# A change to a kernel

A Trainium2 kernel in raw Bass. Each change is traced through the code before it is run; then its result is given, and at the end why.

## The inputs

From the reference program:

~~~python
D_MODEL = 1024
BATCH = 1
SEQ = 1024
DEPTH = 1
PLE_DIM = 256
EPS = 1e-6
GLA_HEADS = 4
GLA_DK = 64
GLA_DV = 128
GLA_RANK = 16
GLA_TAU = 16.0
GLA_CHUNK = 64
GLA_WIDTH = GLA_HEADS * GLA_DV
NSA_HEADS = 8
NSA_KV_HEADS = 2
NSA_GROUP = NSA_HEADS // NSA_KV_HEADS
NSA_DH = 64
NSA_WIDTH = NSA_HEADS * NSA_DH
NSA_KVW = NSA_KV_HEADS * NSA_DH
CMP_LEN = 32
CMP_STRIDE = 16
CMP_HIDDEN = 2 * NSA_DH
SLC_BLOCK = 64
SLC_TOPN = 16
WINDOW = 512
Q_BLOCK = 128
N_BRANCH = 3
ROPE_THETA = 500000.0
ROPE_DIM = NSA_DH // 4
MIX_WIDTH = GLA_WIDTH + NSA_WIDTH
SPLIT_SIZES = [
    GLA_HEADS * GLA_DK,
    GLA_HEADS * GLA_DK,
    GLA_WIDTH,
    GLA_RANK,
    GLA_WIDTH,
    NSA_WIDTH,
    NSA_KVW, NSA_KVW,
    NSA_KVW, NSA_KVW,
    NSA_KVW, NSA_KVW,
    NSA_HEADS * N_BRANCH,
    NSA_WIDTH,
]
IN_WIDTH = int(sum(SPLIT_SIZES))
SPLIT_POINTS = [int(v) for v in np.cumsum(SPLIT_SIZES)[:-1]]
kernel_name = "hymba_gla_nsa_sandwich_ple"
_drawn_inputs = setup_inputs
def setup_inputs(seed: int = 0) -> dict:
    key = jax.random.key(seed)
    ks = jax.random.split(key, 24)
    f32 = jnp.float32
    def nrm(k, shape, scale):
        return jax.random.normal(k, shape, f32) * scale
    def gain(k, shape):
        return 1.0 + 0.01 * jax.random.normal(k, shape, f32)
    L = DEPTH
    return {
        "x": nrm(ks[0], (BATCH, SEQ, D_MODEL), 1.0),
        "p": nrm(ks[1], (DEPTH, BATCH, SEQ, PLE_DIM), 1.0),
        "pre_norm": gain(ks[2], (L, D_MODEL)),
        "w_in": nrm(ks[3], (L, D_MODEL, IN_WIDTH), D_MODEL ** -0.5),
        "gla_a_up": nrm(ks[4], (L, GLA_RANK, GLA_HEADS * GLA_DK), GLA_RANK ** -0.5),
        "gla_a_bias": nrm(ks[5], (L, GLA_HEADS * GLA_DK), 0.1),
        "gla_out_norm": gain(ks[6], (L, GLA_DV)),
        "cmp_pos_k": nrm(ks[7], (L, CMP_LEN, NSA_DH), 0.02),
        "cmp_w1_k": nrm(ks[8], (L, CMP_LEN * NSA_DH, CMP_HIDDEN), (CMP_LEN * NSA_DH) ** -0.5),
        "cmp_w2_k": nrm(ks[9], (L, CMP_HIDDEN, NSA_DH), CMP_HIDDEN ** -0.5),
        "cmp_pos_v": nrm(ks[10], (L, CMP_LEN, NSA_DH), 0.02),
        "cmp_w1_v": nrm(ks[11], (L, CMP_LEN * NSA_DH, CMP_HIDDEN), (CMP_LEN * NSA_DH) ** -0.5),
        "cmp_w2_v": nrm(ks[12], (L, CMP_HIDDEN, NSA_DH), CMP_HIDDEN ** -0.5),
        "w_out": nrm(ks[13], (L, MIX_WIDTH, D_MODEL), MIX_WIDTH ** -0.5),
        "post_norm": gain(ks[14], (L, D_MODEL)),
        "ple_proj": nrm(ks[15], (L, PLE_DIM, D_MODEL), PLE_DIM ** -0.5),
        "ple_gate": nrm(ks[16], (L, D_MODEL, D_MODEL), D_MODEL ** -0.5),
        "ple_norm": gain(ks[17], (L, D_MODEL)),
    }
def setup_inputs(seed=0):
    import zlib
    import numpy as np
    out = dict(_drawn_inputs(seed))
    spreads = {}
    factors = {'pre_norm': 4.432,
     'gla_out_norm': 46.924,
     'cmp_pos_k': 90.107,
     'cmp_pos_v': 157.159,
     'post_norm': 124.55,
     'ple_norm': 200.0,
     'gla_a_bias': 2.776}
    for name, (base, spread) in spreads.items():
        noise = np.random.default_rng([zlib.crc32(name.encode()), seed]).standard_normal(out[name].shape)
        drawn = base * np.exp(spread * noise) if base else spread * noise
        out[name] = __import__('jax').numpy.asarray(drawn.astype(out[name].dtype))
    for name, factor in factors.items():
        out[name] = (out[name] * factor).astype(out[name].dtype)
    return out
~~~

## The kernel

This version passes the check below. Parts that the changes do not touch are left out, as marked.

~~~python
from contextlib import ExitStack
import numpy as np
import concourse.bass as bass
from concourse import mybir
F32 = mybir.dt.float32
F32R = mybir.dt.float32r
BF16 = mybir.dt.bfloat16
U16 = mybir.dt.uint16
U32 = mybir.dt.uint32
ALU = mybir.AluOpType
ACT = mybir.ActivationFunctionType
FREE = mybir.AxisListType.X
P = 128
SEQ, DM = 1024, 1024
NT = SEQ // P
KD = DM // P
# ... lines 17 to 20 left out
CLEN, CSTR = 32, 16
# ... lines 22 to 28 left out
GQ, GV_, GA, GZ_ = 0, 512, 1024, 1040
# ... lines 30 to 39 left out
def shape_constants():
# ... lines 41 to 47 left out
    end = np.arange(P, dtype=np.float32) * CSTR + CLEN - 1
    angc = (end[:, None] * inv.astype(np.float32)).astype(np.float32)
# ... lines 50 to 57 left out
    low = 0xF14A
    m = np.zeros((P, M_END), np.uint16)
    m[:, SEQ - P:SEQ] = np.where(k <= q, 0, low)
    m[:, M_WIN:M_WIN + P] = np.where(k > q, 0, low)
    m[:, M_WIN + (WT - 1) * P:M_WIN + WT * P] = np.where(k <= q, 0, low)
    i = np.arange(M_END - M_CMP)[None, :] - 7 * 8
    m[:, M_CMP:] = np.where(i * CSTR + CLEN - 1 <= q, 0, low)
# ... lines 65 to 76 left out
def build_program(nc, a):
# ... lines 78 to 105 left out
    GV = sb("gla_v", [P, NT, 512], F32, R3 + 16384)
    KSW = sb("rot_keys", [P, NT, 4, DH], F32, R4)
    AG = sb("gate_rank_T", [P, SEQ], F32, R4 + 8192)
# ... lines 109 to 141 left out
    GT = sm("gates", [P, NT, NH, 3])
# ... lines 143 to 149 left out
    SU = sm("exp_sum", [P, 4 * 48])
# ... lines 151 to 314 left out
    s_ob = sem("o_half_copied")
    s_oev = sem("o_read")
    s_nend = sem("nsa_tile_end")
# ... lines 318 to 345 left out
    def reader(c, b):
        name = chunks[c][0]
        if name in plain:
            return "A" if b % 2 == 0 else "D"
        return "A" if name in ("pgA", "pgB") else "D"
    order = [(c, b) for c in range(len(chunks)) for b in range(chunks[c][3])]
    read_count = {}
    n_read = {"A": 0, "D": 0}
# ... lines 354 to 357 left out
    def wait_read(eng, c, b):
        eng.wait_ge(s_eva if reader(c, b) == "A" else s_evd, read_count[c, b])
    def wait_chunk_read(eng, c):
        last = {reader(c, b): b for b in range(chunks[c][3])}
        for b in last.values():
            wait_read(eng, c, b)
# ... lines 364 to 370 left out
    for c, k in piece:
        used_count.append((used_count[-1] if used_count else 0) + (c > 0 and k < final_piece(c)))
    def wait_used(eng, i):
        c, k = piece[i]
        if k < final_piece(c):
            eng.wait_ge(s_wused, used_count[i])
        elif k == chunks[c][2] - 1:
            eng.wait_ge(s_bank, bank0[c + 1])
        else:
            eng.wait_ge(s_bank, bank0[c] + 4)
    def normed(t):
        return TMP[:, t]
    def w_hi(i):
        if i < KD:
            return AGH[:, i]
        late = i - (len(piece) - 2)
        return Wh[:, i % SPLIT] if late < 0 else WX[:, late, 0]
    def w_lo(i):
        if i < KD:
            return AGL[:, i]
        late = i - (len(piece) - 2)
        return Wl[:, i % SPLIT] if late < 0 else WX[:, late, 1]
    def w_in(i):
        return AGR[:, i] if i < KD else raw[:, i % RAW]
    def wait_loaded(eng, i):
        if i < KD:
            eng.wait_ge(s_ag[[lo <= i < hi for lo, hi in LOADS].index(True)], 48)
        else:
            eng.wait_ge(s_raw[i % RAW], 16 * ((i - KD) // RAW + 1))
    def turned_parts(u):
        lo, hi = GROUPS[min(u // 4, 2)]
        ks = [2 * (u % 4), 2 * (u % 4) + 1] if u < KD else [u - KD]
        return [(k, lo, hi, bank(3 + u % 5)[:, n * 256:n * 256 + (hi - lo) * P]) for n, k in enumerate(ks)]
    def halves(ap, z, first):
        v = ap.rearrange("p c (n z) -> p (c n) z", z=z)
        return v[:, :, 0:z // 2] if first else v[:, :, z // 2:z]
    def level_bank(lev, half, par):
        return 4 * (lev % 3 == 1 or lev == 6) + 2 * half + par
    qorder = ((3, 2, 1, 0, 4, 5, 6, 7), (7, 0, 6, 1, 5, 2, 4, 3))
    EARLY = 4
    TRING, ORING = 2, 2
    steps = [(kv, qt, br) for kv in range(NKV) for qt in qorder[kv] for br in range(3)]
    def head_column(g):
        return (g % 2 * 2 + g // 2) * P
    def span(qt, br):
        if br == 0:
            return 0, NCMP
        n = qt + 1 if br == 1 else min(qt + 1, WT)
        return (qt + 1 - n) * P, n * P
    units = []
    first_unit = []
    for s, (kv, qt, br) in enumerate(steps):
        first_unit.append(len(units))
        units += [(s, i) for i in range(-(-span(qt, br)[1] // P))]
    first_unit.append(len(units))
    scaler = ("P", "APAP", "VPAP")
    events, event_of = [], {}
    for s_, (kv_, qt_, br_) in enumerate(steps):
        for g_ in range(GRP if br_ else 1):
            event_of[s_, g_] = len(events)
            events.append((s_, g_))
    def masked_count(s, g):
        return sum(1 for t, h in events[:event_of[s, g] + 1] if steps[t][2])
    def turned_width(s):
        return GRP * P if steps[s][2] else 2 * P
    def compressed_count(s):
        return s // 3 + 1
    def bank_pair(s, g):
        return event_of[s, g] % 2 * 2
    def pair_freed(s, g):
        return events[event_of[s, g] - 2] if event_of[s, g] >= 2 else None
    def scores_at(s, g):
        nk = span(*steps[s][1:])[1]
        first = 128 if nk == 640 else 0
        b = bank_pair(s, g)
        return PSUM[:, b:b + 2].rearrange("p a b -> p (a b)")[:, first:first + nk], 512 - first
    def scaled_count(e, s):
        return sum(scaler[br].count(e) for _, _, br in steps[:s + 1])
    stacks = [("q", h, 0) for h in range(4)] + [("c", 0, 0)] + [("k", h, 0) for h in (0, 2, 1, 3)] \
        + [("q", 0, 1), ("k", 0, 1), ("q", 1, 1), ("k", 2, 1), ("q", 2, 1), ("k", 1, 1), ("q", 3, 1), ("k", 3, 1)]
    first_half, soon = 9, 13
    stack_bank = [4, 5, 0, 2, 4, 5, 4, 5, 4] + [5, 4, 5, 4] + [1, 3, 1, 3]
    stack_piece = {9: 1, 10: 1, 11: 3, 12: 3}
    gate_bank = {"nzA": (1, 3, 0, 2), "nzB": (6, 7, 1, 3)}
    WHOLE = 5
    def buffer_free(s):
        if s < 6:
            return 0
        late = EARLY <= s // 3 < EARLY + 2 and s % 3 == 1
        return first_unit[s - 5 + late]
    def stacks_needed(step):
        kv, qt, br = step
        if qt >= NT // 2:
            return len(stacks) if kv else soon
        last = [("q", 2 * kv + 1, 0), ("c", 0, 0) if br == 0 else ("k", (br - 1) * NKV + kv, 0)]
        return max(stacks.index(x) for x in last) + 1
    def attention_timeline():
# ... lines 468 to 503 stand in the diff
            freed = pair_freed(s, 0)
# ... lines 505 to 554 stand in the diff
            best = None
            for rank, kind in enumerate(kinds):
                if not queue[kind]:
                    continue
                op = kind, queue[kind][0]
                deps = [d for d in after[op] if d in ops]
# ... lines 561 to 568 stand in the diff
            eng, dur, _ = ops[op]
            free[eng] = end[op] = start + dur
            queue[op[0]].pop(0)
            line.append(op)
        return line
    timeline = attention_timeline()
    scaled = {"V": s_normd, "A": s_norma, "P": s_norm}
    def probs(s):
        kv, qt, br = steps[s]
        if br == 2 and s // 3 < EARLY:
            return PSL[:, (s // 3) % 2, :, 512:1024]
        return (PCM, PSL, PWN)[br][:, (s // 3) % 2]
    block = ctx.enter_context(nc.Block())
    @block.sync
    def _(sp):
        sp.dma_start(CT[:], a["consts"]).then_inc(s_const, 16)
        sp.dma_start(gpre[:], a["pre_norm"][0].rearrange("(k p) -> p k", p=P),
                     allow_slow_non_contiguous=True).then_inc(s_const, 16)
        def load_x(t):
            sp.dma_start(XN[:, t], a["x"][0, t * P:(t + 1) * P, :]).then_inc(s_x[t], 16)
        def load_rank_pieces(n):
            lo, hi = LOADS[n]
            rows, w = slice(lo * P, hi * P), a["w_in"][0]
            for at, col, size in ((0, NG_, 32), (32, GA, RANK), (48, NKC, 256)):
                sp.dma_start(AGR[:, lo:hi, at:at + size],
                             w[rows, col:col + size].rearrange("(k p) c -> p k c", p=P)).then_inc(s_ag[n], 16)
        def load_piece(i):
            c, k = piece[i]
            name = chunks[c][0]
            if i >= KD + RAW:
                sp.wait_ge(s_wlo, i - RAW + 1)
            dst, s_in = raw[:, i % RAW], s_raw[i % RAW]
            if name in wide:
                k, half = divmod(k, 2)
            rows = slice(k * P, (k + 1) * P)
            w = a["w_in"][0]
            if name[:2] in ("wo", "pg", "pp"):
                w = {"wo": a["w_out"], "pg": a["ple_gate"], "pp": a["ple_proj"]}[name[:2]][0]
                col = 512 * half
            else:
                col = {"gqk": GQ, "gv": GV_, "kv3": NKS, "nq": NQ_, "gz": GZ_, "nzA": NZ_, "nzB": NZ_}[name]
            sp.dma_start(dst, w[rows, col:col + 512]).then_inc(s_in, 16)
        load_x(0)
        load_x(1)
        for n in range(len(LOADS)):
            load_rank_pieces(n)
        for t in range(2, NT):
            load_x(t)
        sp.dma_start(GAU[32:32 + RANK, :], a["gla_a_up"][0]).then_inc(s_gau, 16)
        sp.dma_start(GBI[:], a["gla_a_bias"][0].rearrange("(c p) -> p c", p=P),
                     allow_slow_non_contiguous=True).then_inc(s_gau, 16)
        for i in range(KD, KD + RAW):
            load_piece(i)
        sp.wait_ge(s_wlo, KD)
        for n, (w1, w2, pe) in enumerate((("cmp_w1_k", "cmp_w2_k", "cmp_pos_k"),
                                          ("cmp_w1_v", "cmp_w2_v", "cmp_pos_v"))):
            for l in range(16):
                sp.dma_start(W1[:, n, l], a[w1][0, l * P:(l + 1) * P, :]).then_inc(s_small, 16)
            sp.dma_start(W2[:, n], a[w2][0]).then_inc(s_small, 16)
            sp.dma_start(PB[:, n], a[pe][0].rearrange("(l a) d -> (a d) l", a=2),
                         allow_slow_non_contiguous=True).then_inc(s_small, 16)
        sp.dma_start(GGN[:], a["gla_out_norm"][0].partition_broadcast(P)).then_inc(s_small, 16)
        for i in range(KD + RAW, piece0[cidx["woA"]]):
            load_piece(i)
            if i == piece0[cidx["gqk"]] + 6:
                sp.wait_ge(s_rt, 2)
                sp.dma_start(rrow, RT[0:1, :]).then_inc(s_rst, 16)
            if i == piece0[cidx["nzA"]] + 5:
                sp.wait_ge(s_o, NT)
                sp.wait_ge(s_rst, 16)
                sp.dma_start(RTZ[:], rrow[0].partition_broadcast(P)).then_inc(s_rtz, 16)
            if i == piece0[cidx["gv"]] + 4:
                sp.wait_ge(s_la, 4)
                sp.wait_ge(s_gtr, 1)
                sp.dma_start(GM[:], a["gla_masks"].rearrange("p (l j) -> p l j", j=P)).then_inc(s_gm, 16)
            if i == piece0[cidx["nzB"]] + 4:
                sp.wait_ge(s_qtr, 4)
                sp.dma_start(MK[:], a["masks"]).then_inc(s_mk, 16)
        sp.wait_ge(s_pv, len(units))
        for i in range(piece0[cidx["woA"]], len(piece)):
# ... lines 649 to 671 left out
    def _(pe):
# ... lines 673 to 693 left out
        def rank_up(half, ct):
            pe.matmul(bank(2 * half + ct), GAU[32:32 + RANK, ct * P:(ct + 1) * P],
                      AG[32:32 + RANK, half * 512:half * 512 + 512],
# ... lines 697 to 730 left out
        def project(name, tokens, ready=None, begin=0, first_order=None, between={}):
# ... lines 732 to 734 left out
            for k in range(kt):
# ... lines 736 to 741 left out
                for b in range(4 * col, 4 * col + 4) if name in wide else range(banks):
# ... lines 743 to 748 left out
                    if moving:
                        lo, hi = cuts[b if name in gate_bank else b // 2]
                        ts = slice(0, 512) if name in gate_bank else slice(b % 2 * 512, b % 2 * 512 + 512)
                        ops = ((wh[:, lo:hi], xh[:, ts]), (wh[:, lo:hi], xl[:, ts]), (wl[:, lo:hi], xh[:, ts]))
                        out = bank(gate_bank[name][b] if name in gate_bank else b)[0:hi - lo, :]
                    else:
                        t = place(c, b)[0] if name in wide else b
                        ts = slice(t * P, t * P + P)
                        ops = ((xh[:, ts], wh), (xh[:, ts], wl), (xl[:, ts], wh))
                        out = bank(b)
                    for n, (lhs, rhs) in enumerate(ops):
# ... lines 760 to 818 left out
        for t in range(NT):
            mm = pe.transpose(bank(6)[:, t * 24:t * 24 + 24], AG[0:24, t * P:(t + 1) * P], ident[0:24, 0:24])
# ... lines 821 to 879 left out
        for t in range(NT - 1):
# ... lines 881 to 886 left out
            for ct in range(2):
                mm = pe.matmul(bank(t)[:, ct * 256:ct * 256 + 256], KTN[:, t, ct * P:(ct + 1) * P],
                               GV[:, t, ct * 256:ct * 256 + 256], start=True, stop=True)
# ... lines 890 to 892 left out
        for t in range(NT):
# ... lines 894 to 896 left out
            for ct in range(2):
                for par in range(2):
                    h = 2 * ct + par
                    mm = pe.matmul(bank(t)[:, h * P:(h + 1) * P], ATT[:, t, h], GV[:, t, h * P:(h + 1) * P],
# ... lines 901 to 922 left out
        def gate_end(b):
            c = cidx["nzB"]
            out, cols = bank(gate_bank["nzB"][b]), slice(b * P, (b + 1) * P)
            for k in range(WHOLE, KD):
# ... lines 927 to 937 left out
        def stack_turn(u):
# ... lines 939 to 977 left out
        def scores(n):
            s, g = divmod(n, GRP)
            kv, qt, br = steps[s]
            k0, nk = span(qt, br)
# ... lines 982 to 986 left out
            for c0, c1 in ((0, min(cut, nk)), (cut, nk)):
# ... lines 988 to 993 left out
        def turn(u):
# ... lines 995 to 1013 left out
        def values(u):
# ... lines 1015 to 1035 left out
        for kind, n in timeline:
            if kind == "score":
                scores(n)
            elif kind == "cscore":
                compressed_scores(n)
            elif kind == "turn":
                turn(n)
            elif kind == "values":
                values(n)
            elif kind == "gate_mm":
                gate_piece(n)
            elif kind == "gate_end":
                gate_end(n)
            elif kind == "stack_turn":
                stack_turn(n)
# ... lines 1051 to 1107 left out
    def _(act):
# ... lines 1109 to 1122 left out
        def take_hi(u):
            act.wait_ge(s_xtr, u + 1)
            for k, lo, hi, ps in turned_parts(u):
                ins = act.activation(XTh[:, k, lo * P:hi * P], ps, ACT.Copy, scale=gpre[:, k:k + 1])
# ... lines 1127 to 1148 left out
        def squash_gates():
            wait_chunk_read(act, cidx["ag"])
            act.activation(AG[0:24], AG[0:24], ACT.Sigmoid).then_inc(s_agg, 1)
# ... lines 1152 to 1154 left out
        def read_out(c, banks=None):
            name = chunks[c][0]
            for b in banks or range(chunks[c][3]):
                ps, done = bank(b), bank0[c] + b + 1
                mine = reader(c, b) == "A"
                out = None
                if name in plain and mine:
                    act.wait_ge(s_bank, done)
                    scale = st[:, 2, b:b + 1] if name in ("gv", "nq") else 1.0
                    if name == "gv":
                        out = GV[:, b]
# ... lines 1166 to 1171 left out
                    act.activation(out, ps, ACT.Copy, scale=scale).then_inc(s_eva, 1)
                elif name == "kv3":
                    act.wait_ge(s_bank, done)
                    v = ps.rearrange("p (r w c) -> p r w c", r=2, w=2)
                    act.activation(KSW[:, b].rearrange("p (r c) d -> p r (c d)", r=2), v[:, :, 0], ACT.Copy,
                                   scale=st[:, 2, b:b + 1])
                    act.activation(VS[:, b, :, :, 0:DH], v[:, :, 1].rearrange("p r (c d) -> p r c d", c=2),
                                   ACT.Copy, scale=st[:, 2, b:b + 1]).then_inc(s_vhi, 1)
                elif name == "gz":
# ... lines 1181 to 1185 left out
                    act.activation(SG[:, b % 2], ps, ACT.Sigmoid, scale=st[:, 2, b:b + 1]).then_inc(s_sig, 1)
# ... lines 1187 to 1200 left out
        def softplus(n):
# ... lines 1202 to 1206 left out
            if n == 1:
                act.activation(GLS[:], GLS[:], ACT.Exp, scale=-1.0).then_inc(s_soft, 1)
            else:
                act.activation(GLS[:], GLS[:], ACT.Ln, bias=1.0).then_inc(s_sp, 1)
        def decay_exponents(lev):
            z, x = LEVELS[lev], XB[lev % 3]
            act.wait_ge(s_dec_d, lev + 1)
            act.activation(halves(x, z, True), halves(x, z, True), ACT.Exp, scale=-1.0 / 16)
            act.activation(halves(x, z, False), halves(x, z, False), ACT.Exp, scale=1.0 / 16).then_inc(s_dec_e, 1)
        def decays_from_start():
            act.wait_ge(s_lv, 10)
            act.activation(XB[1][:], GB[:], ACT.Exp, scale=1.0 / 16).then_inc(s_dec_t, 1)
            act.activation(GBL[:], GB[:].rearrange("p c (t j) -> p c t j", j=P)[:, :, :, P - 1], ACT.Exp,
                           scale=1.0 / 16)
        def decays_to_end():
            act.wait_ge(s_ddk, 1)
            act.activation(XB[2][:], XB[2][:], ACT.Exp, scale=1.0 / 16).then_inc(s_dec_t, 1)
# ... lines 1224 to 1229 left out
        def gla_outputs():
            for t in range(NT):
                act.wait_ge(s_o, t + 1)
                act.activation(GV[:, t], bank(t), ACT.Copy).then_inc(s_oge, 1)
        def gla_squares(t):
# ... lines 1235 to 1237 left out
            for h in range(GH):
                ins = act.activation(GSQ[:, h], GV[:, t, h * P:(h + 1) * P], ACT.Square,
                                     accum_out=GSS[:, 0, t * GH + h:t * GH + h + 1])
            ins.then_inc(s_og, 1)
        def split_chunk(name, between, start=0):
            c = cidx[name]
            for k in range(start, chunks[c][2]):
                split_hi(piece0[c] + k)
                for job in between.get(k, ()):
# ... lines 1247 to 1281 left out
        def stack_hi(u):
# ... lines 1283 to 1294 left out
        def exponent(n):
            s, g = divmod(n, GRP)
            kv, qt, br = steps[s]
            nk = span(qt, br)[1]
            act.wait_ge(s_ttr, masked_count(s, g))
            act.activation(probs(s)[:, g, 0:nk], probs(s)[:, g, 0:nk], ACT.Exp, bias=NM[:, n:n + 1],
                           scale=-1.0, accum_out=SU[:, n:n + 1]).then_inc(s_exp, 1)
        def compressed_exponent(s):
            act.wait_ge(s_csub, compressed_count(s))
            x = probs(s)[:, :, 0:NCMP]
            act.activation(x, x, ACT.Exp, scale=DH ** -0.5).then_inc(s_cexp, 1)
# ... lines 1306 to 1321 left out
        def scale_act(n):
            s, g = divmod(n, GRP)
            nk = span(*steps[s][1:])[1]
            act.wait_ge(s_rg, s + 1)
            x = probs(s)[:, g, 0:nk]
            act.activation(x, x, ACT.Copy, scale=RG[:, n:n + 1]).then_inc(s_norma, 1)
        for kind, n in timeline:
            if kind == "exponent":
                exponent(n)
            elif kind == "cexp":
# ... lines 1332 to 1334 left out
            elif kind == "high":
# ... lines 1336 to 1338 left out
            elif kind == "gate_hi":
                split_hi(piece0[cidx["nzB"]] + n)
            elif kind == "gate_sig":
                for b in range(4):
                    gate_sigmoid(1, b)
            elif kind == "stack_hi":
                stack_hi(n)
# ... lines 1346 to 1353 left out
        def output_work(name, between, start=0):
            c = cidx[name]
            for k in range(start, chunks[c][2]):
                split_hi(piece0[c] + k)
                for job in between.get(k, ()):
# ... lines 1359 to 1376 left out
        def split_nsa():
            act.wait_ge(s_nend, 2 * NT)
# ... lines 1379 to 1387 left out
        for t in range(4):
            for half in range(2):
# ... lines 1390 to 1393 left out
                act.activation(SQ[:, t % 2, cols], GATE[:, 4 + t, cols], ACT.Square, scale=DM ** -0.5,
                               accum_out=st2[:, half, 4 + t:5 + t]).then_inc(s_tss, 1)
    @block.gpsimd
    def _(pool):
# ... lines 1398 to 1447 left out
        def gates(s):
# ... lines 1449 to 1457 left out
        def scale_pool(n):
            s, g = divmod(n, GRP)
            nk = span(*steps[s][1:])[1]
            pool.wait_ge(s_rg, s + 1)
            pool.tensor_scalar(probs(s)[:, g, 0:nk], probs(s)[:, g, 0:nk], RG[:, n:n + 1], None,
                               ALU.mult).then_inc(s_norm, 1)
        for kind, n in timeline:
            if kind == "gate_lo":
                split_lo(piece0[cidx["nzB"]] + n)
            elif kind == "cmask":
                compressed_mask(n)
            elif kind == "csub":
                compressed_less_max(n)
            elif kind == "gates":
                gates(n)
            elif kind == "cscale":
# ... lines 1474 to 1502 left out
    def _(dve):
# ... lines 1504 to 1539 left out
        def read_out(c, banks=None):
            name = chunks[c][0]
            for b in banks or range(chunks[c][3]):
# ... lines 1543 to 1546 left out
                if name in plain:
                    dve.wait_ge(s_bank, done)
                    if name in ("gv", "nq"):
                        out = GV[:, b] if name == "gv" else NQ[:, b].rearrange("p h d -> p (h d)")
# ... lines 1551 to 1567 left out
                elif name == "ag":
# ... lines 1569 to 1572 left out
                    if m == 0:
                        dve.tensor_tensor(AG[0:48, cols], ps[0:48], RT[0:48, cols], ALU.mult).then_inc(s_evd, 1)
# ... lines 1575 to 1588 left out
        def rotate(x, cos, sin, n, tmp):
            x1, x2 = x[..., 0:ROT], x[..., ROT:2 * ROT]
            t1, t2 = tmp[0:n, 0], tmp[0:n, 1]
            sh = list(x1.shape)
# ... lines 1593 to 1751 left out
        for t in range(NT):
            dve.wait_ge(s_oge, t + 1)
            dve.wait_ge(s_gain, t + 1)
            dve.tensor_tensor(GZ[:, t], GZ[:, t], GV[:, t], ALU.mult).then_inc(s_gprod, 1)
# ... lines 1756 to 1767 left out
        def gate_mul(half, b):
            cols = slice(half * 512, half * 512 + 512)
            dve.wait_ge(s_sig, 8 + 4 * half + b + 1)
            dve.tensor_tensor(NZ[:, b, cols], NZ[:, b, cols], SG[:, b], ALU.mult).then_inc(s_zm, 1)
        gate_gla(0)
        gate_gla(1)
        for b in range(4):
            gate_z(0, b)
        def stack_lo(u):
            kind, h, half = stacks[u]
            dve.wait_ge(s_qhi, u + 1)
            cols, ps = slice(half * 512, half * 512 + 512), bank(stack_bank[u])
            if kind == "q":
                for par in range(2):
                    ins = dve.tensor_tensor(QS[64:128, 2 * h + par, cols], ps[64 * par:64 * par + 64],
                                            QS[0:64, 2 * h + par, cols].bitcast(F32), ALU.subtract)
            elif kind == "k":
                ins = dve.tensor_tensor(k_lo(h)[:, cols], ps, k_hi(h)[:, cols].bitcast(F32), ALU.subtract)
            else:
                for kc in (KC1, KC2):
                    dve.memset(kc[:, :, NCMP:NCMP + 1].bitcast(F32), 0.0)
                ins = dve.tensor_tensor(KC2[:, :, 0:NCMP],
                                        ps[:, 0:P].rearrange("p (c j) -> p c j", c=2)[:, :, 0:NCMP],
                                        KC1[:, :, 0:NCMP].bitcast(F32), ALU.subtract)
            ins.then_inc(s_qlo, 1)
        def ready_buffer(s):
            if s < 2:
                dve.wait_ge(s_mk, 16)
                dve.wait_ge(s_gend, NT)
            if s == 3 * EARLY:
                dve.wait_ge(s_zm, 8)
            if s >= 6:
                dve.wait_ge(s_pt, buffer_free(s))
        def compressed_sum(s):
            ready_buffer(s)
            if s == 0:
                dve.memset(PCM[:, :, :, NCMP:64], 0.0)
            dve.wait_ge(s_cqk, compressed_count(s))
            v = bank(bank_pair(s, 0)).rearrange("p (g a j) -> p g j a", g=GRP, a=2)
            dve.tensor_reduce(probs(s)[:, :, 0:NCMP], v[:, :, 0:NCMP], FREE, ALU.add).then_inc(s_csum, 1)
        def compressed_max(s):
            if s >= 6:
                dve.wait_ge(s_csub, compressed_count(s) - 2)
            dve.wait_ge(s_cmask, compressed_count(s))
            dve.tensor_reduce(CMX[:, (s // 3) % 2], probs(s)[:, :, 0:NCMP], FREE, ALU.max).then_inc(s_cmax, 1)
        def mask_max(n):
            s, g = divmod(n, GRP)
            kv, qt, br = steps[s]
            nk = span(qt, br)[1]
            m0 = {1: SEQ - nk, 2: M_WIN + WT * P - nk}[br]
            if g == 0:
                ready_buffer(s)
            dve.wait_ge(s_qk, masked_count(s, g))
            dve.tensor_tensor_reduce(probs(s)[:, g, 0:nk], scores_at(s, g)[0], MK[:, m0:m0 + nk].bitcast(BF16),
                                     -(DH ** -0.5), 3.0e38, ALU.add, ALU.min,
                                     NM[:, n:n + 1]).then_inc(s_ttr, 1)
        def gate_over_sum(s):
            kv, qt, br = steps[s]
            n = slice(GRP * s, GRP * s + GRP)
            if br == 0:
                dve.wait_ge(s_cexp, compressed_count(s))
                dve.tensor_reduce(SU[:, n], probs(s)[:, :, 0:NCMP], FREE, ALU.add).then_inc(s_cadd, 1)
                dve.wait_ge(s_cadd, compressed_count(s))
            else:
                dve.wait_ge(s_exp, masked_count(s, GRP - 1))
            dve.reciprocal(RG[:, n], SU[:, n]).then_inc(s_rcp, 1)
        def scale_dve(n):
            s, g = divmod(n, GRP)
            nk = span(*steps[s][1:])[1]
            dve.wait_ge(s_rg, s + 1)
            x = probs(s)[:, g, 0:nk]
            dve.tensor_scalar(x, x, RG[:, n:n + 1], None, ALU.mult).then_inc(s_normd, 1)
        def tile_lo(u):
            s, i = units[u]
            w = turned_width(s)
            dve.wait_ge(s_phi, u + 1)
            if u < 4:
                dve.wait_ge(s_bank, bank0[cidx["nzB"] + 1])
            dve.tensor_tensor(PTl[:, u % 4, 0:w], bank(4 + u % TRING)[:, 0:w], PTh[:, u % 4, 0:w].bitcast(F32),
                              ALU.subtract).then_inc(s_plo, 1)
        def output_tile(j):
            kv, qt, _ = steps[3 * j]
            dve.wait_ge(s_ob, j + 1)
            o = bank(6 + j % ORING)[0:64].rearrange("p (r a q) -> p r a q", a=2, r=2)
            ob = OB[:].rearrange("p (r a q) -> p r a q", a=2, r=2)
            for par in range(2):
                ins = dve.tensor_tensor(OT[64 * par:64 * par + 64], o[:, par], ob[:, par], ALU.add)
            ins.then_inc(s_oev, 1)
            dve.wait_ge(s_oev, j + 1)
            if j == 0:
                dve.wait_ge(s_zm, 8)
            z = NZ[:, 2 * kv:2 * kv + 2, qt * P:(qt + 1) * P]
            dve.tensor_tensor(z, z, OT[:], ALU.mult).then_inc(s_nend, 1)
        for kind, n in timeline:
            if kind == "mask_max":
                mask_max(n)
            elif kind == "csum":
                compressed_sum(n)
            elif kind == "cmax":
                compressed_max(n)
            elif kind == "gate":
                gate_over_sum(n)
            elif kind == "scaleV":
                scale_dve(n)
            elif kind == "low":
                tile_lo(n)
            elif kind == "output":
                output_tile(n)
            elif kind == "gate_z":
                gate_z(1, n)
            elif kind == "gate_mul":
                gate_mul(1, n)
            elif kind == "first_mul":
                gate_mul(0, n)
            elif kind == "stack_lo":
                stack_lo(n)
        for u in range(8):
            cols = slice(u % 2 * 512, u % 2 * 512 + 512)
            dve.wait_ge(s_mhi, u + 1)
            dve.tensor_tensor(MGl[:, u // 2, cols], bank(u), MGh[:, u // 2, cols].bitcast(F32),
                              ALU.subtract).then_inc(s_mlo, 1)
        for m in range(4):
            dve.wait_ge(s_nhi, m + 1)
            dve.tensor_tensor(MNl[:, m], NZ[:, m], MNh[:, m].bitcast(F32), ALU.subtract).then_inc(s_nlo, 1)
        def add_normed(x, t, stats, gain, done):
            link(dve.scalar_tensor_tensor(TMP[:, t % 3], x[:, t], stats[:, 2, t:t + 1], gain[:],
                                          ALU.mult, ALU.mult))
            dve.tensor_tensor(H[:, t], H[:, t], TMP[:, t % 3], ALU.add).then_inc(done, 1)
        def make_h(group):
            dve.wait_ge(s_hr, group + 1)
            for t in range(4 * group, 4 * group + 4):
                add_normed(MIX, t, st, GPO, s_hh)
        def turn_h(group):
            for k in range(KD):
                cols = slice(group * 512, group * 512 + 512)
                dve.wait_ge(s_hhi, KD * group + k + 1)
                dve.tensor_tensor(HTl[:, k, cols], bank(k), HTh[:, k, cols].bitcast(F32),
                                  ALU.subtract).then_inc(s_hlo, 1)
        read_out(cidx["woA"])
        for u in range(4):
            cols = slice(u % 2 * 512, u % 2 * 512 + 512)
            dve.wait_ge(s_pphi, u + 1)
            dve.tensor_tensor(pTl[:, u // 2, cols], bank(4 + u), pTh[:, u // 2, cols].bitcast(F32),
                              ALU.subtract).then_inc(s_pplo, 1)
        dve.wait_ge(s_gn, 32)
        dve.wait_ge(s_h, 16 * NT)
        make_h(0)
        read_out(cidx["woB"])
        turn_h(0)
        make_h(1)
        turn_h(1)
        read_out(cidx["ppA"])
        dve.wait_ge(s_er, 1)
        for t in range(4):
            add_normed(GATE, t, st2, GPL, s_eo)
        def last_e(t, half):
            cols = slice(512 * half, 512 * half + 512)
            dve.wait_ge(s_bank, bank0[cidx["ppB"]] + 2 * t + half + 1)
            g = GATE[:, 4 + t, cols]
            dve.tensor_tensor(g, bank(4 * half + t), g, ALU.mult).then_inc(s_te, 1)
        def last_out(t):
            dve.wait_ge(s_tr, t + 1)
            dve.scalar_tensor_tensor(normed(t)[:], GATE[:, 4 + t], st2[:, 2, 4 + t:5 + t], GPL[:],
                                     ALU.mult, ALU.mult).then_inc(s_to, 1)
        def last_tile(t):
            y = (TMP[:, 2], YL[:])[t - 2]
# ... lines 1934 to 1969 left out
~~~

## The check

Each version is built for the chip and then run in the instruction-level simulator with its race detector on. The run must end, and the outputs must be finite and agree with the reference within bounds. A version can fail by a data race, a semaphore race, a deadlock, NaN or inf, wrong values, a read of memory that it has not written, or a refusal by the build. The simulator fills memory that was never written with NaN and refuses most reads of bytes that still belong to an earlier tile.

## Change 1, to the kernel above

~~~diff
--- before.py
+++ after.py
@@ -468,36 +468,36 @@
         ops, after = {}, {}
         for k in range(KD):
             if k >= 2:
-                ops["gate_hi", k] = "A", 640, 5
+                ops["gate_hi", k] = "A", 630, 5
                 after["gate_hi", k] = [("gate_mm", k - 3)]
-                ops["gate_lo", k] = "G", 1380, 0
+                ops["gate_lo", k] = "G", 1310, 0
                 after["gate_lo", k] = [("gate_hi", k)]
             if k < WHOLE:
-                ops["gate_mm", k] = "P", 2720, 5
+                ops["gate_mm", k] = "P", 2880, 5
                 after["gate_mm", k] = [("gate_lo", k)]
         for b in range(4):
-            ops["gate_end", b] = "P", 680 * (KD - WHOLE), 5
+            ops["gate_end", b] = "P", 680 * (KD - WHOLE) + 160, 5
             after["gate_end", b] = [("gate_lo", KD - 1)]
             ops["gate_z", b] = "V", 690, 0
             after["gate_z", b] = [("gate_end", b)]
-            ops["first_mul", b] = "V", 600, 100
+            ops["first_mul", b] = "V", 680, 100
             after["first_mul", b] = []
-            ops["gate_mul", b] = "V", 600, 0
+            ops["gate_mul", b] = "V", 680, 0
             after["gate_mul", b] = [("gate_sig", 0), ("gate_z", 3)]
-        ops["gate_sig", 0] = "A", 4800, 0
+        ops["gate_sig", 0] = "A", 5320, 0
         after["gate_sig", 0] = [("gate_z", 2), ("first_mul", 3)]
         for u, (kind, _, half) in enumerate(stacks):
             before = [v for v in range(u) if stack_bank[v] == stack_bank[u]]
             late = 16 if u >= soon else 0
-            ops["stack_turn", u] = "P", {"q": 450, "k": 1130, "c": 450}[kind], late
+            ops["stack_turn", u] = "P", {"q": 600, "k": 1100, "c": 450}[kind], late
             after["stack_turn", u] = [("stack_lo", v) for v in before[-1:]]
             if u in stack_piece:
                 after["stack_turn", u] += [("gate_mm", stack_piece[u])]
             elif half:
                 after["stack_turn", u] += [("gate_end", 3), ("gate_z", gate_bank["nzB"].index(stack_bank[u]))]
-            ops["stack_hi", u] = "A", {"q": 1220, "k": 500, "c": 280}[kind], late
+            ops["stack_hi", u] = "A", {"q": 1200, "k": 600, "c": 280}[kind], late
             after["stack_hi", u] = [("stack_turn", u)]
-            ops["stack_lo", u] = "V", {"q": 1420, "k": 600, "c": 280}[kind], late
+            ops["stack_lo", u] = "V", {"q": 1390, "k": 690, "c": 290}[kind], late
             after["stack_lo", u] = [("stack_hi", u)]
         for s, step in enumerate(steps):
             nk = span(*step[1:])[1]
@@ -505,50 +505,65 @@
             after_pair = lambda f: [] if f is None else [("mask_max", GRP * f[0] + f[1]) if steps[f[0]][2] else ("csum", f[0])]
             reuse = ("turn", buffer_free(s) - 1)
             if step[2] == 0:
-                ops["cscore", s] = "P", 500, s
+                ops["cscore", s] = "P", 600, s
                 after["cscore", s] = after_pair(freed) + [("stack_lo", stacks_needed(step) - 1)]
-                for kind, eng, dur, *deps in (("csum", "V", 650, ("cscore", s), reuse), ("cmask", "G", 950, ("csum", s)),
-                                              ("cmax", "V", 400, ("cmask", s)), ("csub", "G", 950, ("cmax", s)),
-                                              ("cexp", "A", 550, ("csub", s)), ("gate", "V", 600, ("cexp", s)),
-                                              ("gates", "G", 400, ("gate", s)), ("cscale", "G", 950, ("gates", s))):
+                for kind, eng, dur, *deps in (("csum", "V", 680, ("cscore", s), reuse), ("cmask", "G", 670, ("csum", s)),
+                                              ("cmax", "V", 400, ("cmask", s)), ("csub", "G", 610, ("cmax", s)),
+                                              ("cexp", "A", 410, ("csub", s)), ("gate", "V", 620, ("cexp", s)),
+                                              ("gates", "G", 200, ("gate", s)), ("cscale", "G", 610, ("gates", s))):
                     ops[kind, s] = eng, dur, s
                     after[kind, s] = deps + [("gate_mul", 3)] * (s == 3 * EARLY)
                 continue
             for g in range(GRP):
                 n = GRP * s + g
-                ops["score", n] = "P", 0.9 * nk + 60, s
+                ops["score", n] = "P", 0.86 * nk + 290, s
                 after["score", n] = after_pair(pair_freed(s, g)) + [("stack_lo", stacks_needed(step) - 1)]
-                ops["mask_max", n] = "V", 1.04 * nk + 120, s
+                ops["mask_max", n] = "V", 1.04 * nk + 158, s
                 after["mask_max", n] = [("score", n), reuse]
-                ops["exponent", n] = "A", 0.83 * nk + 250, s
+                ops["exponent", n] = "A", 0.845 * nk + 375, s
                 after["exponent", n] = [("mask_max", n)]
                 e = scaler[step[2]][g]
-                ops["scale" + e, n] = e if e != "P" else "G", {"V": 0.6, "A": 0.83, "P": 3.0}[e] * nk + 150, s
+                ops["scale" + e, n] = e if e != "P" else "G", {"V": 0.7, "A": 0.84, "P": 2.5}[e] * nk + {"V": 210, "A": 285, "P": 285}[e], s
                 after["scale" + e, n] = [("gates", s)]
-            ops["gate", s] = "V", 180, s
+            ops["gate", s] = "V", 173, s
             after["gate", s] = [("exponent", GRP * s + GRP - 1)]
-            ops["gates", s] = "G", 400, s
+            ops["gates", s] = "G", 200, s
             after["gates", s] = [("gate", s)]
         for u, (s, i) in enumerate(units):
             j = s // 3
             few = steps[s][2] == 0
-            ops["turn", u] = "P", 220 if few else 430, s
+            ops["turn", u] = "P", 380 if few else 600, s
             after["turn", u] = ([("scale" + scaler[steps[s][2]][g], GRP * s + g) for g in range(GRP)]
                                 if steps[s][2] else [("cscale", s)]) + [("low", u - TRING), ("stack_lo", soon - 1)]
-            ops["high", u] = "A", 420 if few else 600, s
+            ops["high", u] = "A", 384 if few else 597, s
             after["high", u] = [("turn", u), ("values", u - 4)] + [("gate_lo", KD - 1) if u < 3 else ("gate_end", 3)] * (u < 4)
-            ops["low", u] = "V", 420 if few else 720, s
+            ops["low", u] = "V", 418 if few else 686, s
             after["low", u] = [("high", u)] + [("gate_end", 3)] * (u < 4)
-            ops["values", u] = "P", 430, s
+            ops["values", u] = "P", 690, s
             after["values", u] = [("low", u), ("output", j - ORING), ("gate_z", j if j < ORING else 3)]
         for j in range(2 * NT):
             ops["half", j] = "A", 600, 3 * j + 2
             after["half", j] = [("values", first_unit[3 * j + 3] - 1), ("output", j - 1)]
-            ops["output", j] = "V", 900, 3 * j + 2
+            ops["output", j] = "V", 1300, 3 * j + 2
             after["output", j] = [("half", j), ("gate_mul", 3)]
         kinds = ["values", "half", "output", "low", "high", "turn", "gate", "gates", "cmax", "cexp", "csub", "cmask", "cscale", "scaleV", "scaleA", "scaleP",
                  "exponent", "csum", "mask_max", "cscore", "score", "gate_z", "gate_mul", "first_mul", "gate_sig", "stack_lo", "stack_hi", "stack_turn",
                  "gate_lo", "gate_hi", "gate_mm", "gate_end"]
+        overlap = {"P": 162, "V": 83, "A": 103, "G": 28}
+        hand = {"PV": 37, "PA": 36, "VP": 55, "AP": 55, "GP": 80, "AV": 32, "VA": 35, "VG": 80, "AG": 80, "GV": 60, "GA": 60}
+        users = {op: [] for op in ops}
+        for op in ops:
+            for d in after[op]:
+                if d in ops:
+                    users[d].append(op)
+        rest = {}
+        def remaining(op):
+            if op not in rest:
+                e = ops[op][0]
+                rest[op] = ops[op][1] + max([remaining(u) + hand.get(e + ops[u][0], 0) for u in users[op]], default=0)
+            return rest[op]
+        for op in reversed(list(ops)):
+            remaining(op)
         queue = {k: sorted(n for kind, n in ops if kind == k) for k in kinds}
         free, end, line = {"P": 0, "V": 3000, "A": 3000, "G": 0}, {}, []
         while len(line) < len(ops):
@@ -561,8 +576,8 @@
                 if any(d not in end for d in deps):
                     continue
                 eng, dur, s = ops[op]
-                start = max([free[eng]] + [end[d] + 200 for d in deps])
-                key = (start + 10 * s, start, s, rank)
+                start = max([free[eng] - overlap[eng]] + [end[d] + hand.get(ops[d][0] + eng, 0) for d in deps])
+                key = (start - 0.002 * rest[op], start, s, rank)
                 if best is None or key < best[0]:
                     best = key, op
             (_, start, _, _), op = best
~~~

### Trace

1. The diff, in order.
 - Gate costs (`gate_hi` to `gate_sig`): only duration numbers in `ops`. The operations named touch nzB banks (6, 7, 1, 3), SG, NZ.
 - Stack costs: durations for `stack_turn`, `stack_hi`, `stack_lo`; banks 4, 5, 0, 2, 1, 3.
 - Step costs: durations for scores, maxima, exponents, scales, gates; bank pairs 0-1 and 2-3, PCM/PSL/PWN.
 - Unit costs: `turn`, `high`, `low`, `values`, `output`; banks 4-5 and 6-7, PTh/PTl.
 - New tables `overlap`, `hand`, `users`, `rest` and the function `remaining`.
 - New `start` and `key`. No emitted instruction, wait or `after` edge changes; only the order of `timeline` can.

2. Does the new Python build a full list? `users` has a key for each op, and the append is guarded by `if d in ops`, so `("turn", -1)` and `("gate_mm", -1)` are skipped. `overlap` has P, V, A, G, the only engine letters, since `e if e != "P" else "G"` maps the Pool scaler. `hand.get(..., 0)` covers same-engine pairs. The edges are those of the loop that already drains `ops`, so `remaining` meets no cycle.

3. Recursion depth? `for op in reversed(list(ops))` starts at `output 15`, `half 15`, `output 14`. `output 13` reaches `values` of tile 15 and its few units. Each earlier tile stops at memoised later ones; a new chain is tens of calls, not hundreds. It closes.

4. Can an op be listed before something it waits for? `if any(d not in end for d in deps): continue` still stands. A start 162 ns before `free["P"]` shifts modelled time only. The list stays a topological order of `after`, and each engine emits in that list order. Deadlock can come only from a wait that `after` does not cover.

5. Within a kind, order is fixed by `queue[kind][0]` over sorted numbers. So `s_qk`/`s_ttr` with `masked_count`, `s_cqk`/`s_csum` with `compressed_count`, `s_rcp` and `s_rg` by `s+1`, and `s_phi`/`s_plo` by `u+1` keep their meaning. The suspects are counters or memory shared by two kinds.

6. Probability slots. Step 6 uses the PCM slot of step 0: `buffer_free(6)` is `first_unit[1]` = 1, so unit 0 is turned. Step 13 is late: `first_unit[9]` covers steps up to 8, and step 8 (br 2, tile 2) used `PSL[:, 0, :, 512:1024]`, which the 640-wide row of step 13 touches. The last step, 47, waits for `first_unit[42]`, through step 41. `after` carries the same edge as `reuse`, and `dve.wait_ge(s_pt, buffer_free(s))` enforces it whatever the order.

7. The wait on `s_zm` at step 12 is in `csum`; can PWN at step 14 be written before it? Each tile has 9 events, so csum 12 is event 36, and `pair_freed(13, 1)` is event 36. Score (13,1) follows csum 12, and every `mask_max` of step 14 follows that of (13,1) on the same queue. Closed.

8. Score banks. Event 37, (13,0), takes banks 2-3; its predecessor there is (11,3), and `after_pair` holds it. Pairs reused by `cscore` use the same function. Closed for scores against scores.

9. Units. `turn u` needs `low u-2` for bank `4 + u%2`. `high u` needs `values u-4` for the four-slot PTh. `values` needs `output j-2` for bank `6 + j%2`, and `gate_z` for banks 6 and 7. All are edges, so reordering respects them.

10. `gate_sig` depends on `gate_z 2` but emits all four sigmoids. Could V block on an A op behind it before `gate_z 3` is listed? The modelled sigmoid takes 5320 ns, so anything later on A ends that much later. `gate_end 3` costs 2200 ns and carries a very long `rest`, since `high 3` and all that follows depends on it. `gate_z 3` therefore has an earlier key than a V user of a later A op. Closed by the sizes, not by an edge.

11. `s_norm` is shared: `scaled` maps "P" to it, and `scaled_count("P", s)` counts 1 for br 0 and 2 for each masked step: 1, 3, 5 through step 2, then 6. `cscale` and `scaleP` are separate kinds. Were `cscale 3` listed before the last `scaleP` of step 2, count 5 would be reached early. The old key had `10 * s` against this; the new one has not.

12. Following that on G. `gates` is in step order. After `gates 3`, `cscale 3` starts at `end[gates]`, that is `free`, while the waiting `scaleP` of step 2 starts at `free - 28`. Its key is 28 lower, and `0.002 * rest` overturns that only for a gap of 14000 ns. Step 2 has 4 units, so its `turn` comes two turn-high-low hops before unit 9, and its `rest` is the larger. The order holds.

13. The reverse: `cscale s` against `scaleP` of s+1. A 1024-wide `scaleP` lasts 2845 against 610, so its `rest` may exceed that of `cscale` by about 2000 ns, worth 4 ns of key. Right after `gates s+1` the 28 ns again favours `cscale`. Only a third G op placed between would remove the advantage. A `cmask` or `csub` of the next tile would need a larger `rest` than `cscale s`; with a wide step s+1 that tile is many units later, so it has a smaller one. For one-unit tiles the values are close, and this corner is not excluded.

14. Banks 1 and 3. Stacks 13 to 16 use them, and 640-wide scores from step 13 do too, while kv 0 requires only `soon` = 13 stacks. No printed edge orders these two. The old tag 16 cost 160 ns of key; now the stacks lose by `rest`: they are needed at step 24 (unit 74) and compete with units 5 to 20, roughly 50000-70000 ns, or 100-140 ns of key. That is about the same penalty.

15. Is there room before step 13? Score (13,0) needs `mask_max` (11,3), which needs step 5 turned, 16 units. Stacks 13-16 are ready once `gate_z 3` is done, near unit 3. A stack pair needs about 5600 ns, the gap is some 20000 ns, and the turn-high-low ring (2009 ns per two units) leaves PE gaps. It probably fits, though the dearer `turn` and `values` narrow those gaps. The waits inside `scores` and `stack_turn` are left out, so this cannot be settled exactly.

16. Weighing. Operands, buffers and waits are unchanged, and most orders are forced by edges. The least protected accesses are wide scores against stacks 13-16 in banks 1 and 3, and the shared `s_norm`. For the latter the `free[eng] - overlap[eng]` term keeps step order in the main cases. Neither is shown to break. The forecast is a pass; a race from one of these two would be the likeliest failure.

Verdict before the run: it passes the check (chance of passing: 70 in 100).

### Result

The version failed with a data race.

~~~text
RaceCondition: Single-core race (core 0)
WRITE(o_sum_124) without proper synchronization with prior op READ(o_sum_124) which is DVE instruction #653, but this WRITE is only synchronized with DVE instructions through #652.
Prior Instruction I-9380 : DVE TensorTensor wait:S[o_read]>=9 out=[dt.float32@nsa_zT_75_set+2944:[[4096, 128], [1024, 2], [1, 128]]] in=[dt.float32@nsa_zT_75_set+2944:[[4096, 128], [1024, 2], [1, 128]], dt.float32@o_sum_124_set:[[256, 128], [1, 256]]] op=AluOpType.mult  update:S[nsa_tile_end]++1
Current Instruction I-9388 : DVE TensorTensor wait:S[o_half_copied]>=10 out=[dt.float32@o_sum_124_set:[[256, 64], [1, 256]]] in=[dt.float32@psum_set+3584:[[4096, 64], [1, 256]], dt.float32@o_low_half_123_set:[[512, 64], [1, 256]]] op=AluOpType.add 
~~~

## Trying a fix

No step of the trace looked at `OT`. The prior op waits for `o_read` at 9, so it is the multiply of `output_tile(8)`, reading `OT` as DVE #653. The current op waits for `o_half_copied` at 10: the first add of `output_tile(9)`, overwriting `OT`. Its ordering reaches only #652. `s_oev` covers the adds, not the multiply, and `s_ob` says nothing of it. Earlier a DVE op queued behind the multiply, such as a `low`, likely carried completion round through PE or ACT; the costs, `start` and `key` changed the order and removed that cover. Before tile j is added, j multiplies must have finished. `s_nend` rises once per multiply, so `output_tile` can wait for j. An `after` edge would order only the list. No other printed timeline job shows this same-engine reuse.

~~~diff
--- before.py
+++ after.py
@@ -1864,4 +1864,6 @@
             kv, qt, _ = steps[3 * j]
             dve.wait_ge(s_ob, j + 1)
+            if j > 0:
+                dve.wait_ge(s_nend, j)
             o = bank(6 + j % ORING)[0:64].rearrange("p (r a q) -> p r a q", a=2, r=2)
             ob = OB[:].rearrange("p (r a q) -> p r a q", a=2, r=2)
~~~

Both adds of tile j now follow the multiply of tile j-1, whatever stands between them. The awaited j increments come from earlier entries of the same queue, and the next increment comes after the wait, so neither a deadlock nor a semaphore race arises. ACT's final wait for `2 * NT` keeps its count. The remaining risk is another access that leaned on the old order, such as `s_norm` or banks 1 and 3, hidden behind this first message. Chance of passing: 82 in 100.

The patched version passed the check.

The pass confirms that the missing wait before `OT` is overwritten was the fault, and that no race in `s_norm` or banks 1 and 3 stops this version; it was not run on a chip. It does not show which of the costs, `start` or `key` moved the list. The wait cures the fault and keeps the whole change. It gives up only the chance to start the next adds before the multiply completes. Two alternating `OT` buffers, not tried here, should also do if space allows: the adds that the `s_oev` wait of tile j+1 covers stand behind the multiply of tile j in the same queue.

## Why change 1 failed

The deciding rule comes from the check's message and the code: on one engine too, a compute instruction that writes over a buffer needs a wait or an explicit drain that covers the completion of the last compute instruction that read it. The waits inside the Scalar copy that raises `s_ob` are in left-out lines; that they do not cover the multiply is read from the message. On a chip (not run), the VectorE FIFO and the likely Scalar copy between make harm unlikely. The Trainium skill's VectorE page measures same-engine read-after-write, which is not this case.

The trace in hindsight. No step visited `OT`. Step 1 listed `output` under banks 6-7 and PTh/PTl only. Step 9 then said "All are edges, so reordering respects them", having checked PSUM banks and PT slots. The edge `("output", j - 1)` on `half` orders list positions and does not show that the closing multiply has completed.

Step 4's claim on deadlock was sound for deadlock. It never asked which same-engine accesses rely on intervening work. Step 5's "The suspects are counters or memory shared by two kinds" was false: `OT` is written and read by the one kind `output`, and a fixed order within a kind did not protect it.

Tile 9 was the place to test. It has qt 0 and three units in all, after the 14 of tile 8. Its `low` ops do not depend on `output 8` and fit the four PT slots, so they can precede it and leave no later DVE completion in the chain.

Step 16 therefore wrongly ranked banks 1 and 3 and `s_norm` as the least protected; the patched version passed with both as they were. The recounted figures (16 and 74 units, 2845 ns, events 36 and 37) stand. The ring of step 15 is 600 + 597 + 686 plus hand-offs of 36, 32 and 55, which is 2006 ns and not 2009, a slip that changes nothing. The time estimates of steps 10 and 12 to 15 were not measured.

To carry over. When a change reorders a static schedule, list each buffer reused on one engine, alone or in rotation, and name the completion wait, direct or through other engines, between its last read and next write. If only intervening work supplies it, test the shortest iteration.
